# A change to a kernel

A Trainium2 kernel in Tile. Each change is traced through the code before it is run; then its result is given, and at the end why.

## The inputs

From the reference program:

~~~python
D_MODEL = 1024
BATCH = 1
SEQ = 2048
DEPTH = 2
N_MIXERS = 2
CONV_K = 4
EPS = 1e-6
M_INNER = 2 * D_MODEL
M_HEADS = 4
M_DV = M_INNER // M_HEADS
M_DK = M_DV // 2
M_CHUNK = 64
R_WIDTH = 3 * D_MODEL // 2
R_BLOCKS = 8
R_BS = R_WIDTH // R_BLOCKS
LRU_C = 8.0
N_A = (DEPTH + 1) // 2
N_B = DEPTH // 2
kernel_name = "hybrid_mlstm_rglru_trunk"
_drawn_inputs = setup_inputs
def setup_inputs(seed: int = 0) -> dict:
    key = jax.random.key(seed)
    ks = iter(jax.random.split(key, 32))
    nrm = lambda shape, scale: jax.random.normal(next(ks), shape, jnp.float32) * scale
    i_w = 3 * M_INNER + 2 * M_HEADS
    lam_u = jax.random.uniform(next(ks), (N_B, R_WIDTH), jnp.float32, 0.9, 0.999)
    sig = lam_u ** (1.0 / LRU_C)
    b_f = jnp.broadcast_to(jnp.linspace(3.0, 6.0, M_HEADS, dtype=jnp.float32), (N_A, M_HEADS))
    return {
        "x": nrm((BATCH, SEQ, D_MODEL), 1.0),
        "ln_g": 1.0 + nrm((DEPTH, D_MODEL), 0.05),
        "final_g": 1.0 + nrm((D_MODEL,), 0.05),
        "m_w_in": nrm((N_A, D_MODEL, i_w), D_MODEL ** -0.5),
        "m_conv_w": nrm((N_A, CONV_K, M_INNER), CONV_K ** -0.5),
        "m_conv_b": nrm((N_A, M_INNER), 0.02),
        "m_w_q": nrm((N_A, M_HEADS, M_DV, M_DK), M_DV ** -0.5),
        "m_w_k": nrm((N_A, M_HEADS, M_DV, M_DK), M_DV ** -0.5),
        "m_w_v": nrm((N_A, M_HEADS, M_DV, M_DV), M_DV ** -0.5),
        "m_b_i": nrm((N_A, M_HEADS), 0.1),
        "m_b_f": b_f + nrm((N_A, M_HEADS), 0.1),
        "m_norm_w": 1.0 + nrm((N_A, M_INNER), 0.05),
        "m_skip": 1.0 + nrm((N_A, M_INNER), 0.05),
        "m_w_out": nrm((N_A, M_INNER, D_MODEL), M_INNER ** -0.5),
        "r_w_in": nrm((N_B, D_MODEL, 2 * R_WIDTH), D_MODEL ** -0.5),
        "r_conv_w": nrm((N_B, CONV_K, R_WIDTH), CONV_K ** -0.5),
        "r_conv_b": nrm((N_B, R_WIDTH), 0.02),
        "r_w_a": nrm((N_B, R_BLOCKS, R_BS, R_BS), R_BS ** -0.5),
        "r_b_a": nrm((N_B, R_WIDTH), 0.02),
        "r_w_x": nrm((N_B, R_BLOCKS, R_BS, R_BS), R_BS ** -0.5),
        "r_b_x": nrm((N_B, R_WIDTH), 0.02),
        "r_lam": jnp.log(sig / (1.0 - sig)),
        "r_w_out": nrm((N_B, R_WIDTH, D_MODEL), R_WIDTH ** -0.5),
    }
def setup_inputs(seed=0):
    import zlib
    import numpy as np
    out = dict(_drawn_inputs(seed))
    spreads = {}
    factors = {'m_conv_b': 3.146,
     'm_b_i': 200.0,
     'm_skip': 3.378,
     'r_b_a': 52.608,
     'r_b_x': 23.994,
     'm_norm_w': 3.182}
    for name, (base, spread) in spreads.items():
        noise = np.random.default_rng([zlib.crc32(name.encode()), seed]).standard_normal(out[name].shape)
        drawn = base * np.exp(spread * noise) if base else spread * noise
        out[name] = __import__('jax').numpy.asarray(drawn.astype(out[name].dtype))
    for name, factor in factors.items():
        out[name] = (out[name] * factor).astype(out[name].dtype)
    return out
~~~

## The kernel

This version passes the check below. Parts that the changes do not touch are left out, as marked.

~~~python
from contextlib import ExitStack
import concourse.bass as bass
import concourse.tile as tile
from concourse import mybir
from concourse.masks import make_identity
F32 = mybir.dt.float32
F32R = mybir.dt.float32r
I32 = mybir.dt.int32
AF = mybir.ActivationFunctionType
ALU = mybir.AluOpType
PSUM = bass.MemoryType.PSUM
P = 128
T = 2048
DM = 1024
KD = DM // P
TB = 512
NTB = T // TB
NTC = T // P
H = 4
DV = 512
DK = 256
KV = DV // P
MI = H * DV
EPS = 1e-6
VEC = [("g0", 8), ("g1", 8), ("gf", 8), ("mcw", 64), ("mcb", 16), ("nw", 16), ("sk", 16),
       ("rcw", 48), ("rcb", 12), ("rba", 12), ("rbx", 12), ("lam", 12)]
VOFF = {}
_o = 0
for _n, _w in VEC:
    VOFF[_n] = _o
# ... lines 31 to 51 stand in the diff
        return self.rg.tile([P, 516], F32R, tag="wk", name=name, bufs=10)
    def psum(self, name):
        return self.pm.tile([P, 512], F32, tag="mm", name=name)
    def slot(self, w=512):
        return self.rg.tile([P, 2 * 516], F32R, tag="s", name="s")[:, 0:2 * w]
    def raw(self):
        return self.rg.tile([P, 516], F32, tag="raw", name="raw", bufs=8)[:, 0:512]
    def raws(self, src, names):
        out = {}
        for nm in names:
            out[nm] = self.raw()
            self.nc.sync.dma_start(out[nm], src[:, ("11", "21", "22", "12").index(nm)])
        return out
    def split(self, t, keep=None):
        w = t.shape[1]
        both = self.slot(w)
        hi, lo = both[:, 0:w], both[:, w:2 * w]
        self.K.split_into(hi, lo, t, "a", "v")
        if keep is not None:
            self.nc.gpsimd.dma_start(keep, both.bitcast(F32))
        return hi, lo
    def kept(self, keep, w=512):
        both = self.slot(w)
        self.nc.sync.dma_start(both.bitcast(F32), keep)
        return both[:, 0:w], both[:, w:2 * w]
    def weights(self, src, keep, again, part=None):
        if part == "early":
            A = self.raws(src, ("11", "12"))
            return {nm: self.split(A[nm]) for nm in A}
        out = {}
        if again:
            A = self.raws(src, ("22",) if part else ("11", "12", "22"))
# ... lines 84 to 89 left out
        A = self.raws(src, ("21", "22", "11", "12") if part else ("11", "21", "22", "12"))
        def comb(a, b, op):
            t = self.rg.tile([P, 516], F32, tag="sum", name="sum", bufs=3)[:, 0:512]
            self.nc.vector.tensor_tensor(t, a, b, op=op)
            return t
        if part is None:
            out["11"] = self.split(A["11"])
        s1 = comb(A["21"], A["22"], ALU.add)
        s2 = comb(s1, A["11"], ALU.subtract)
        out["s2"] = self.split(s2, keep[1])
        out["s3"] = self.split(comb(A["11"], A["21"], ALU.subtract), keep[2])
        if part is None:
            out["12"] = self.split(A["12"])
        out["s1"] = self.split(s1, keep[0])
        out["22"] = self.split(A["22"])
        out["s4"] = self.split(comb(A["12"], s2, ALU.subtract), keep[3])
        return out
    def invrms(self, acc):
        rc = self.rg.tile([P, 4], F32, tag="rc", name="rc", bufs=4)
        self.K.stats_sum(self.rg, self.pm, [acc], rc, "mm")
        return rc
    def rows(self, rc):
        pb = self.psum("rows")
        for c in range(4):
            self.nc.tensor.matmul(pb[:, c * P:(c + 1) * P], rc[:, c:c + 1].to_broadcast([P, P]), self.K.ident,
# ... lines 115 to 120 stand in the diff
        return self.places.pop((nm, j), None) or self.place(nm, j)
    def operand(self, nm, j, src, eng):
        hi, lo = (t[:, 0:TB] for t in self.take(nm, j))
        self.K.split_into(hi, lo, src, "a", eng)
        return hi, lo
    def scale(self, xs, rc, row=None, ks=range(KD)):
        pb = self.rows(rc) if rc is not None else row
        if row is not None and rc is not None:
            self.nc.scalar.copy(row, pb)
            pb = row
        for k in ks:
            self.nc.vector.scalar_tensor_tensor(xs[k], xs[k], self.K.v(self.gain, k), pb, op0=ALU.mult, op1=ALU.mult)
    def parts(self, U, xs, nm, eng):
# ... lines 134 to 139 stand in the diff
        return self.rg.tile([P, TB], F32, tag="x", name="x", bufs=8)
    def ahead(self):
        return [self.temp("t2", x, j) for x in "hl" for j in range(4)]
    def back(self, f, U, nm, j, eng):
        hi, lo = U[nm, j]
        eng.tensor_tensor(f, hi.bitcast(F32), lo.bitcast(F32), op=ALU.add)
    def backs(self, U):
        f1 = [self.temp("t1", "h", j) for j in range(4)]
        f2 = [self.temp("t4", "l", j) for j in range(4)]
        for j in range(4):
            self.back(f1[j], U, "u11", j, self.nc.vector)
            self.back(f2[j], U, "u21", j, self.nc.vector)
        return f1, f2
    def combos(self, U, xs, rc, fs, row=None, held=False):
        f1, f2 = fs
        v = self.nc.vector
        pb = self.rows(rc)
        if row is not None:
            self.nc.scalar.copy(row, pb)
            pb = row
        if held:
            us = [self.temp("t4", "l", j) for j in range(4)] + [self.temp("t1", "h", j) for j in range(4)]
        else:
            us = xs if row is not None else [self.x() for _ in range(KD)]
        for j in range(4):
            for k in (j, j + 4):
                v.scalar_tensor_tensor(us[k], xs[k], self.K.v(self.gain, k), pb, op0=ALU.mult, op1=ALU.mult)
            x12, x22 = us[j], us[j + 4]
            t = self.temp("t4", "h", j)
            v.tensor_tensor(t, x22, x12, op=ALU.subtract)
            U["t3", j] = self.operand("t3", j, t, "v")
            v.tensor_tensor(x12, x12, f1[j], op=ALU.subtract)
            v.tensor_tensor(f1[j], f1[j], t, op=ALU.add)
            U["t2", j] = self.operand("t2", j, f1[j], "v")
        for j in range(4):
            U["u22", j] = self.operand("u22", j, us[j + 4], "v")
            if held:
                us[j + 4] = f2[j]
            v.tensor_tensor(us[j + 4], f2[j], f1[j], op=ALU.subtract)
        for j in range(4):
            U["t1", j] = self.operand("t1", j, us[j], "v")
        for j in range(4):
            U["t4", j] = self.operand("t4", j, us[j + 4], "v")
    def product(self, ps, s, U, nm, first, last, resumed=None):
        hi, lo = s
# ... lines 185 to 188 left out
    def early(self, n, weights, U, out, mid=()):
        p1, late = [], None
        for i in range(n + 1):
            if i < n:
                W = weights(i)
                a = self.psum("pa")
                self.product(a, W["11"], U, "u11", True, True)
                p1.append(self.wk("p1")[:, 0:TB])
                with self.K.tc.high_priority():
                    self.nc.scalar.copy(p1[i], a)
            if late:
                self.product(late[1], late[0]["12"], U, "u21", False, True)
                out(i - 1)(0, 0, lambda d: self.nc.scalar.copy(d, late[1]))()
            late = W, a
            if i < len(mid) and mid[i]:
                mid[i]()
        return p1
    def group(self, W, U, out, mid={}, p1=None):
# ... lines 207 to 219 left out
        u2 = self.wk("u2")[:, 0:TB]
# ... lines 221 to 224 left out
        u3 = p1
# ... lines 226 to 240 left out
class Trunk:
    def __init__(self, ctx, tc, vecs, gbias):
        self.tc = tc
        self.nc = nc = tc.nc
        cp = ctx.enter_context(tc.tile_pool(name="const", bufs=1))
        self.cp = cp
        self.tail = []
        self.vec = cp.tile([P, NVEC], F32, name="vec")
        nc.sync.dma_start(self.vec, vecs)
        self.gb = cp.tile([64, 2], F32, name="gb")
        nc.sync.dma_start(self.gb, gbias)
        self.ident = cp.tile([P, P], F32, name="ident")
        make_identity(nc, self.ident)
        self.ones = cp.tile([P, 1], F32, name="ones")
        nc.vector.memset(self.ones, 1.0)
        self.one1 = cp.tile([1, 1], F32, name="one1")
        nc.vector.memset(self.one1, 1.0)
        self.mhalf = cp.tile([P, 4], F32, name="mhalf")
        nc.vector.memset(self.mhalf, -0.5)
        self.lc = cp.tile([P, 48], F32, name="lc")
        self.gT = cp.tile([P, 64], F32, name="gT")
        self.wlT = cp.tile([P, 64], F32, name="wlT")
        self.enT = cp.tile([P, 64], F32, name="enT")
        self.dl = cp.tile([P, 64], F32, name="dl")
# ... lines 265 to 271 left out
        nc.scalar.activation(le, le, AF.Exp, scale=-1.0)
# ... lines 273 to 285 left out
    def mm3(self, out, sh, sl, mh, ml, first, last, resumed=False):
        mm = self.nc.tensor.matmul
        mm(out, sh, mh, start=first, stop=False, skip_group_check=resumed)
        mm(out, sh, ml, start=False, stop=False, skip_group_check=resumed)
        mm(out, sl, mh, start=False, stop=last, skip_group_check=resumed)
    def log1p01(self, part, e, w):
        nc = self.nc
        r = e.shape[0]
        d, s, a = (part(r, w) for _ in range(3))
        nc.vector.tensor_scalar(d, e, 2.0, None, op0=ALU.add)
        nc.vector.reciprocal(d, d)
        nc.vector.tensor_tensor(s, e, d, op=ALU.mult)
        nc.vector.tensor_tensor(d, s, s, op=ALU.mult)
        co = [1.0 / (2 * k + 1) for k in range(9)]
        nc.vector.tensor_scalar(a, d, co[8], co[7], op0=ALU.mult, op1=ALU.add)
        for k in range(6, 0, -1):
            nc.vector.tensor_tensor(a, a, d, op=ALU.mult)
            nc.vector.tensor_scalar(a, a, co[k], None, op0=ALU.add)
        nc.vector.tensor_tensor(a, a, d, op=ALU.mult)
# ... lines 305 to 311 stand in the diff
            tp, rg, pm = S.tp, S.rg, S.pm
            wk, psum = S.wk, S.psum
            S.fix()
            G = tp.tile([P, 2, 64], F32, name="G")
            hist = tp.tile([P, 16, 3], F32, name="hist")
            nc.vector.memset(hist, 0.0)
            NE = 6
            first = [2 * m + 1 for m in range(NE)]
            middle = [("q", 0), ("s", 0), ("q", 1), ("s", 2), ("q", 2), ("s", 4), ("q", 3), ("s", 6)]
            middle += [("s", i) for i in (8, 10, 12, 14, 13, 15)]
            order = []
            for s in range(2):
                order += [(k, i, s) for k, i in [("early", i) for i in first[2 * s:]] + [("late", i) for i in first] + middle]
            ready = []
            def prefetch(n):
                while order and len(ready) < n + (order[0][0] == "early"):
                    kind, i, s = order.pop(0)
                    if kind == "q":
                        ready.append(q_weights(woq[i], D["wq"][i], s))
                    else:
                        ready.append(S.weights(wxz[i], D["wx"][i], s, None if kind == "s" else kind))
            def stream(n=2, ahead=True):
                if not ahead:
                    prefetch(n)
                with tc.high_priority():
                    prefetch(n)
                return ready.pop(0)
            def q_weights(src, keep, again):
                A, out = {}, {}
                for nm, q in (("11", 0), ("12", 3), ("21", 1), ("22", 2)):
                    if again and nm == "21":
                        continue
                    for kk in range(2):
                        A[nm, kk] = t = rg.tile([P, 516], F32, tag="raw", name="raw", bufs=8)
# ... lines 346 to 354 left out
                def comb(t, a, b, op):
                    nc.vector.tensor_tensor(t, a, b, op=op)
                    return t
                emit("11", both("11"))
                emit("12", both("12"))
                if again:
                    emit("s2")
                    emit("s3")
                    emit("22", both("22"))
                    emit("s1")
                    emit("s4")
                    return out
                s3 = []
                for kk in range(2):
                    s3.append(comb(rg.tile([P, 516], F32, tag="sum", name="sum", bufs=3), A["11", kk], A["21", kk],
                                   ALU.subtract))
                    comb(A["21", kk], A["21", kk], A["22", kk], ALU.add)
                    comb(A["11", kk], A["21", kk], A["11", kk], ALU.subtract)
                    comb(A["12", kk], A["12", kk], A["11", kk], ALU.subtract)
                emit("s2", both("11"))
                emit("s3", s3)
                emit("22", both("22"))
# ... lines 377 to 382 stand in the diff
                return xs
            def squares(xs, t1=False):
                acc = S.temp("t1", "l", 0) if t1 else wk("acc")[:, 0:TB]
                for k, x in enumerate(xs):
                    if k == 0:
                        nc.scalar.activation(acc, x, AF.Square)
                    else:
                        sq = S.temp("t1", "l", 1 + k % 3) if t1 else wk("sq")[:, 0:TB]
                        nc.scalar.activation(sq, x, AF.Square)
                        nc.vector.tensor_tensor(acc, acc, sq, op=ALU.add)
                return acc
            def load(b):
                xs = fetch([S.x() for _ in range(KD)], b)
                return xs, squares(xs)
            def ahead(b):
                return fetch(S.ahead(), b)
            def o_group(W, h, s, U):
                def product(banks, w, nm, first):
                    for c in range(4):
                        cs = slice(c * P, (c + 1) * P)
                        for j in range(4):
                            hi, lo = w[j // 2]
                            ns = slice(j % 2 * 258, j % 2 * 258 + 258)
                            uh, ul = U[nm, j]
                            self.mm3(banks[c][:, 0:258], uh[:, cs], ul[:, cs], hi[:, ns], lo[:, ns],
                                     first and j == 0, j == 3, not first)
                def banks(nm):
                    return [psum(nm) for _ in range(4)]
                def pair(ts, c):
                    return ts[c // 2][:, c % 2 * 258:c % 2 * 258 + 258]
# ... lines 413 to 417 left out
                def result(half, n, ps, base):
                    for c2 in range(2):
                        t = wk("os")
                        for c in (c2 * 2, c2 * 2 + 1):
# ... lines 422 to 424 left out
                            if base is None:
                                src = ps[c]
                            else:
                                nc.vector.tensor_tensor(d[:, 0:w], ps[c][:, 0:w], pair(base, c)[:, 0:w], op=ALU.add)
                                src = d
# ... lines 430 to 457 left out
            def xm_out(m2, s):
                prev = {}
                def out(mi, ni, put):
# ... lines 461 to 464 left out
                    def rest():
                        nc.vector.tensor_copy(x[:, 0:3], hist[:, m])
                        nc.vector.tensor_copy(hist[:, m], x[:, TB:TB + 3])
                        bs = slice(n * TB, (n + 1) * TB)
# ... lines 469 to 475 left out
            def z_out(m2, s):
                def out(mi, ni, put):
                    z = wk("z")[:, 0:TB]
                    self.tail.append(put(z))
                    def rest():
# ... lines 481 to 485 left out
            def out_of(i, s):
                return (z_out if i % 2 else xm_out)(i // 2, s)
            with tc.high_priority():
                xs, acc = load(0)
                prefetch(1)
                x1 = ahead(1)
                acc1 = squares(x1, True)
            pb = S.rows(S.invrms(acc))
            U = {}
            for k in range(KD):
                S.scale(xs, None, pb, (k,))
                nm = ("u11", "u21")[k // 4]
                U[nm, k % 4] = S.operand(nm, k % 4, xs[k], "v")
            ew = []
            for s in range(2):
                t = []
                def stat():
                    t[:] = [S.invrms(acc1), (xs[0:4], xs[4:8])]
                def norm():
                    S.combos(U, x1, *t, held=True)
                p1 = S.early(NE, lambda j: ew[j] if j < 2 * s else stream(1, s), U, lambda j: out_of(first[j], s),
                             ([] if s else [None, None]) + [stat, norm])
                for j, i in enumerate(first):
                    S.group(stream(), U, out_of(i, s), p1=p1[j])
# ... lines 510 to 515 stand in the diff
                            gates = self.gates(wk, pm, G, D)
                        continue
                    if s == 0 and j == 1:
                        lt = wk("lam")
                        parts = iter(range(8))
                        def lpart(r, w):
                            i = next(parts) * 64
                            return lt[0:r, i:i + w]
                        self.decay_rates(lpart)
                    next(gates, None)
                    if s == 0 and j == 5:
                        xs, acc = load(2)
                    if s or j < len(middle) - 1:
                        n2 = {}
                        if s == 0 and j == len(middle) - 3:
                            rc = []
                            n2 = {"t2": lambda: rc.append(S.invrms(acc)), "t1": lambda: S.scale(xs, rc[0])}
                        S.group(W, U, out_of(i, s), n2)
                        continue
                    V, n1 = {}, []
                    with tc.high_priority():
                        er = [S.raws(wxz[i], ("11", "12")) for i in first[0:2]]
# ... lines 538 to 545 left out
                    U = V
                    x1, acc1 = n1[0:KD], n1[KD]
# ... lines 548 to 572 left out
        nc.scalar.activation(e, e, AF.Exp, scale=-1.0)
# ... lines 574 to 600 left out
        dec, en, wl, nq = t("gdec"), t("gen"), t("gwl"), t("gnq", 1)
        nc.scalar.activation(dec, Q, AF.Exp, bias=mp, scale=-1.0)
        nc.vector.tensor_tensor(en, F, Q, op=ALU.add)
        nc.scalar.activation(en, en, AF.Exp, scale=-1.0)
        nc.vector.tensor_scalar(nq, Q[:, P - 1:P], -1.0, None, op0=ALU.mult)
        nc.scalar.activation(wl, g, AF.Exp, bias=nq)
# ... lines 607 to 616 left out
    def split_into(self, hi, lo, src, hi_eng, lo_eng):
        nc = self.nc
        if hi_eng == "a":
            a = nc.scalar.copy(hi, src)
        else:
            a = nc.vector.tensor_copy(hi, src)
        b = (nc.gpsimd if lo_eng == "p" else nc.vector).tensor_tensor(lo, src, hi.bitcast(F32), op=ALU.subtract)
        return a, b
# ... lines 625 to 630 left out
    def phase_a2(self, wq, wk, wv, D):
        tc, nc = self.tc, self.nc
        BL = 256
        NB = T // BL
        with ExitStack() as ctx:
            wp = ctx.enter_context(tc.tile_pool(name="w2", bufs=1, reuse_waits="tile"))
            xp = ctx.enter_context(tc.tile_pool(name="x2", bufs=1, reuse_waits="tile"))
            lp = ctx.enter_context(tc.tile_pool(name="l2", bufs=2, reuse_waits="tile"))
            ob = ctx.enter_context(tc.tile_pool(name="o2", bufs=1, reuse_waits="tile"))
            sp = ctx.enter_context(tc.tile_pool(name="s2", bufs=1, reuse_waits="tile"))
            va = ctx.enter_context(tc.tile_pool(name="v2", bufs=1, reuse_waits="tile"))
            dp = ctx.enter_context(tc.tile_pool(name="d2", bufs=2, reuse_waits="tile"))
            pk = ctx.enter_context(tc.tile_pool(name="psK", bufs=1, space=PSUM, reuse_waits="tile"))
            pr = ctx.enter_context(tc.tile_pool(name="psR", bufs=4, space=PSUM, reuse_waits="tile"))
            p1 = ctx.enter_context(tc.tile_pool(name="psS", bufs=1, space=PSUM, reuse_waits="tile"))
# ... lines 646 to 672 left out
                        w[nm] = (pool.tile([P, KV, 256], F32R, tag=nm + "wh", name=nm + "wh"),
                                 pool.tile([P, KV, 256], F32R, tag=nm + "wl", name=nm + "wl"))
# ... lines 675 to 853 left out
            def norm(h, b, S):
                rs = S["rs"]
                return [nc.scalar.activation(hn, hn, AF.Identity, bias=rs[:, 1, c:c + 1], scale=rs[:, 0, c:c + 1])
                        for c, hn in enumerate(S["hh"])]
# ... lines 858 to 876 left out
            S, steps = project(*blocks[0])
# ... lines 878 to 881 left out
            late = None
            for i, (h, b) in enumerate(blocks):
# ... lines 884 to 901 left out
                late = (h, b, S)
# ... lines 903 to 905 left out
            finish(*late)
    def stats_sum(self, pool, psp, sums, rc, tag):
        nc = self.nc
        ps = psp.tile([P, 512], F32, tag=tag, name="ssum")
        for c in range(4):
            for i, a in enumerate(sums):
# ... lines 912 to 914 left out
        nc.vector.tensor_scalar(x, ps[:, 0:4], 1.0 / DM, EPS, op0=ALU.mult, op1=ALU.add)
# ... lines 916 to 920 left out
            nc.tensor.matmul(pb[:, c * P:(c + 1) * P], rc[:, c:c + 1].to_broadcast([P, P]), self.ident,
                             start=True, stop=True)
        return pb
    def phase_b(self, xT, wout, rwin, rgate, rwout, D, outT):
        self.phase_b1(xT, wout, rwin, D)
        self.phase_b2(rgate, rwout, D, outT)
    def phase_b1(self, xT, wout, rwin, D):
# ... lines 928 to 943 stand in the diff
                with tc.high_priority():
# ... lines 945 to 1032 stand in the diff
            def xr_out(m2, s):
                def out(mi, ni, put):
                    m, n = m2 * 2 + mi, s * 2 + ni
                    x = wk("xr")
                    put(x[:, 3:3 + TB])
                    def rest():
                        nc.vector.tensor_copy(x[:, 0:3], hist[:, m])
                        nc.vector.tensor_copy(hist[:, m], x[:, TB:TB + 3])
                        c = wk("xc")[:, 0:TB]
                        self.conv(c, x, "rcw", "rcb", m)
                        nc.gpsimd.dma_start(D["xr"][m, :, n * TB:(n + 1) * TB], c)
                    return rest
                return out
            def g_out(m2, s):
                def out(mi, ni, put):
                    m, n = m2 * 2 + mi, s * 2 + ni
                    g = wk("g")[:, 0:TB]
                    end = s == 1 and m2 == NG - 1
# ... lines 1051 to 1053 left out
                    if end and (mi, ni) != (0, 0):
                        self.tail.append(a)
                    def rest():
                        a = nc.scalar.activation(g, g, AF.Silu)
                        if end and (mi, ni) != (0, 0):
                            self.tail.append(a)
                        nc.gpsimd.dma_start(D["g"][m, :, n * TB:(n + 1) * TB], g)
                    return rest
# ... lines 1062 to 1102 stand in the diff
        with ExitStack() as ctx:
            gp = ctx.enter_context(tc.tile_pool(name="g4", bufs=2, reuse_waits="tile"))
            tp = ctx.enter_context(tc.tile_pool(name="t4", bufs=2, reuse_waits="tile"))
            wp = ctx.enter_context(tc.tile_pool(name="w4", bufs=4, reuse_waits="tile"))
            pm = ctx.enter_context(tc.tile_pool(name="psB", bufs=8, space=PSUM, reuse_waits="tile"))
            steps = []
            lag = 5
            for t in range(8 * NTB + lag):
                if t < 8 * NTB:
                    steps.append(("g", t // 8, t % 8))
                if t >= lag:
                    steps += [("r", (t - lag) // 8, (t - lag) % 8 * 3 + i) for i in range(3)]
            order = list(steps)
            ready = []
            def fetch(kind, b, i):
                m = 896 if kind == "g" else 512
                pool = gp if kind == "g" else wp
                keep = D["gw" if kind == "g" else "ow"][i]
                if b > 0:
                    both = pool.tile([P, 2 * m], F32R, tag="w" + kind, name="w" + kind)
                    nc.sync.dma_start(both.bitcast(F32), keep)
                    return both[:, 0:m], both[:, m:2 * m]
                raw = pool.tile([P, m], F32, tag="wr" + kind, name="wr", bufs=2)
# ... lines 1126 to 1139 left out
            def kept(n):
                while len(stores) > n:
                    keep, both = stores.pop(0)
                    nc.gpsimd.dma_start(keep, both.bitcast(F32))
# ... lines 1144 to 1150 left out
            def psum(name):
                return pm.tile([P, TB], F32, tag="mm", name=name)
# ... lines 1153 to 1158 left out
            def load(b, p):
                c = tp.tile([P, 3, TB], F32, tag="xc", name="xc", bufs=4)
                hi = tp.tile([P, 3, TB], F32R, tag="xch", name="xch")
                lo = tp.tile([P, 3, TB], F32R, tag="xcl", name="xcl")
                src = D["xr"][p * 3:p * 3 + 3, :, b * TB:(b + 1) * TB]
                nc.sync.dma_start(c, src.rearrange("k p t -> p k t"))
                if b == 0 and p == 0:
                    for t in range(3):
                        self.first += self.split_into(hi[:, t], lo[:, t], c[:, t], "a", "v")
                else:
                    self.split_into(hi, lo, c, "a", "v")
                return c, hi, lo
            def gates(b, p, xs, ys):
                R = tp.tile([P, 3, TB], F32, tag="R", name="R")
                A = tp.tile([P, 3, TB], F32, tag="A", name="A")
# ... lines 1174 to 1207 left out
                hi = tp.tile([P, 3, TB], F32R, tag="yh", name="yh", bufs=4)
                lo = tp.tile([P, 3, TB], F32R, tag="yl", name="yl", bufs=4)
# ... lines 1210 to 1247 left out
                            sacc = tp.tile([P, TB], F32, tag="sacc", name="sacc", bufs=1)
                            nc.scalar.activation(sacc, x, AF.Square)
                        else:
                            sq = tp.tile([P, TB], F32, tag="sq", name="sq")
# ... lines 1252 to 1287 left out
def host(inputs):
# ... lines 1289 to 1302 left out
    wr = w[:, 2 * MI:3 * MI].reshape(2, 2, 2, P, H, 2, 256)
# ... lines 1304 to 1314 left out
    for n in "qkv":
        w = f["m_w_" + n][0]
        o["w" + n] = np.ascontiguousarray(w.reshape(H, KV, P, -1).transpose(0, 2, 1, 3))
    o["wout"] = np.ascontiguousarray(f["m_w_out"][0].reshape(16, P, DM))
# ... lines 1319 to 1324 left out
        for nm in ("r_w_a", "r_w_x"):
# ... lines 1326 to 1330 left out
                    rg[p, :, i] = m[ti * P:(ti + 1) * P, to * P:(to + 1) * P]
                    i += 1
    o["rgate"] = rg.reshape(4, P, 1792)
    o["gbias"] = np.stack([np.repeat(f["m_b_i"][0], 16), np.repeat(f["m_b_f"][0], 16)], axis=1)
    return o
def trunk_kernel(tc, xT, woq, wxz, wq, wk, wv, wout, rwin, rgate, rwout, vecs, gbias, outT):
    with ExitStack() as ctx:
        K = Trunk(ctx, tc, vecs, gbias)
# ... lines 1339 to 1348 stand in the diff
def kernel(**inputs):
    import numpy as _np
    import concourse.bacc as _bacc
    import concourse.tile as _tile
    from concourse import mybir as _mybir
    from concourse.bass_utils import run_bass_kernel_spmd as _run
    laid = host(inputs)
    nc = _bacc.Bacc("TRN2", target_bir_lowering=False, num_devices=1)
    arrays, args = {}, []
    for name in _INS:
        a = _np.ascontiguousarray(laid[name])
        arrays[f"in_{name}_dram"] = a
        args.append(nc.dram_tensor(f"in_{name}_dram", a.shape, _mybir.dt.from_np(a.dtype), kind="ExternalInput").ap())
    args.append(nc.dram_tensor("out_0_dram", (KD, P, T), F32, kind="ExternalOutput").ap())
# ... lines 1363 to 1367 left out
~~~

## The check

Each version is built for the chip and then run in the instruction-level simulator with its race detector on. The run must end, and the outputs must be finite and agree with the reference within bounds. A version can fail by a data race, a semaphore race, a deadlock, NaN or inf, wrong values, a read of memory that it has not written, or a refusal by the build. The simulator fills memory that was never written with NaN and refuses most reads of bytes that still belong to an earlier tile. Tile gives a tile its slot at its first write; tiles of one tag take their slots in the order in which the code first writes them, while other ready work may be reordered; a deadlock over slots is found when the kernel is built.

## Change 1, to the kernel above

~~~diff
--- before.py
+++ after.py
@@ -31,21 +31,22 @@
     _o += _w
 NVEC = _o
 class Slab:
-    def __init__(self, K, ctx, gain):
-        self.K, self.nc, self.gain = K, K.nc, gain
+    def __init__(self, K, ctx, gain, paired=False):
+        self.K, self.nc, self.gain, self.paired = K, K.nc, gain, paired
+        self.other = {}
+        if paired:
+            self.ta = ctx.enter_context(K.tc.tile_pool(name="ta" + gain, bufs=1, reuse_waits="tile"))
         tc = K.tc
         self.tp = ctx.enter_context(tc.tile_pool(name="tp" + gain, bufs=1, reuse_waits="tile"))
         self.rg = ctx.enter_context(tc.tile_pool(name="rg" + gain, bufs=8, reuse_waits="tile"))
         self.pm = ctx.enter_context(tc.tile_pool(name="ps" + gain, bufs=8, space=PSUM, reuse_waits="tile"))
         self.places = {}
-    def fix(self, spare=0):
-        self.spare = []
+    def fix(self):
         for nm in ("u11", "t2", "t3", "u21", "t1", "t4", "u22"):
             for j in range(4):
-                if nm == "t1" and j < spare:
-                    self.spare += [self.tp.tile([P, TB], F32, tag=f"{nm}{x}{j}", name="spare") for x in "hl"]
-                else:
-                    self.places[nm, j] = self.place(nm, j)
+                self.places[nm, j] = self.place(nm, j)
+    def pair(self, nm, j, dtype=F32):
+        return (self.ta if nm in ("t3", "u22", "t1") else self.tp).tile([P, 2 * TB], dtype, tag=f"{nm}{j}", name=f"{nm}{j}")
     def wk(self, name):
         return self.rg.tile([P, 516], F32, tag="wk", name=name, bufs=10)
     def wkr(self, name):
@@ -115,6 +116,10 @@
                              start=True, stop=True)
         return pb
     def place(self, nm, j):
+        if self.paired:
+            self.other.pop((nm, j), None)
+            t = self.pair(nm, j, F32R)
+            return t[:, 0:TB], t[:, TB:2 * TB]
         n = 516 if nm == "t3" else TB
         return tuple(self.tp.tile([P, n], F32R, tag=f"{nm}{x}{j}", name=f"{nm}{x}{j}") for x in "hl")
     def take(self, nm, j):
@@ -134,6 +139,11 @@
         for j in range(4):
             U[nm, j] = self.operand(nm, j, xs[j], eng)
     def temp(self, nm, x, j):
+        if self.paired:
+            if (nm, j) not in self.other:
+                t = self.pair(nm, j)
+                self.other[nm, j] = {"h": t[:, 0:TB], "l": t[:, TB:2 * TB]}
+            return self.other[nm, j].pop(x)
         self.places.pop((nm, j), None)
         return self.tp.tile([P, 516 if nm == "t3" else TB], F32, tag=f"{nm}{x}{j}", name="temp")[:, 0:TB]
     def x(self):
@@ -305,7 +315,7 @@
         nc.vector.scalar_tensor_tensor(a, a, 1.0, s, op0=ALU.add, op1=ALU.mult)
         nc.vector.tensor_scalar(a, a, 2.0, None, op0=ALU.mult)
         return a
-    def phase_a1(self, xT, woq, wxz, D):
+    def phase_a1(self, xT, woq, wxz, wout, D):
         tc, nc = self.tc, self.nc
         with ExitStack() as ctx:
             S = Slab(self, ctx, "g0")
@@ -377,6 +387,19 @@
                 emit("s1", both("21"))
                 emit("s4", both("12"))
                 return out
+            def wout_sums(k):
+                A = {}
+                for nm, kk, c in (("11", k, 0), ("21", k, 512), ("22", k + 8, 512), ("12", k + 8, 0)):
+                    A[nm] = S.x()
+                    nc.sync.dma_start(A[nm], wout[kk, :, c:c + 512])
+                def comb(out, a, b, op):
+                    nc.vector.tensor_tensor(A[out], A[a], A[b], op=op)
+                comb("22", "21", "22", ALU.add)
+                comb("21", "11", "21", ALU.subtract)
+                comb("11", "22", "11", ALU.subtract)
+                comb("12", "12", "11", ALU.subtract)
+                for nm, i in (("22", 0), ("11", 1), ("21", 2), ("12", 3)):
+                    S.split(A[nm], D["ws"][i, k])
             def fetch(xs, b):
                 for k, x in enumerate(xs):
                     nc.sync.dma_start(x, xT[k, :, b * TB:(b + 1) * TB])
@@ -510,6 +533,8 @@
                 gates = iter(())
                 for j, (kind, i) in enumerate(middle):
                     W = stream()
+                    if s == 1 and j < 8:
+                        wout_sums(j)
                     if kind == "q":
                         o_group(W, i, s, U)
                         if i == H - 1 and s == 1:
@@ -928,16 +953,20 @@
         tc, nc = self.tc, self.nc
         NG = 6
         with ExitStack() as ctx:
-            S = Slab(self, ctx, "g1")
+            S = Slab(self, ctx, "g1", True)
             tp, rg, wk, psum = S.tp, S.rg, S.wk, S.psum
-            S.fix(1)
             hist = tp.tile([P, 2 * NG, 3], F32, name="hist")
             nc.vector.memset(hist, 0.0)
-            order = [("w", k, 0) for _ in range(NTB) for k in range(16)]
-            alternate = [0, 1, NG, 2, NG + 1, 3, NG + 2, 4, NG + 3, 5, NG + 4, NG + 5]
-            order += [("s", i, 0) for i in alternate]
+            steps = (("u11", "11"), ("t2", "s2"), ("u21", "12"), ("t3", "s3"), ("t1", "s1"), ("t4", "22"), ("u22", "s4"))
+            order = [("w", (nm, k), s) for s in range(2) for _, nm in steps for k in range(8)]
             first = [NG + i for i in range(NG - 1)]
-            rest = [0, 1, 2, 3, 4, 5, NG + 5]
+            order += [(kind, i, 0) for kind in ("early",) for i in first]
+            alternate = []
+            for i, g in enumerate(first):
+                alternate += [("late", g), ("s", i)]
+            alternate += [("s", NG - 1), ("s", 2 * NG - 1)]
+            order += [(kind, i, 0) for kind, i in alternate]
+            rest = [0, 1, 2, 3, 4, 5, 2 * NG - 1]
             order += [("early", i, 1) for i in first[2:]] + [("late", i, 1) for i in first] + [("s", i, 1) for i in rest]
             ready = []
             def stream(n=2):
@@ -945,88 +974,119 @@
                     while order and len(ready) < n + (order[0][0] == "early"):
                         kind, i, s = order.pop(0)
                         if kind == "w":
-                            ready.append(w_weights(wout[i]))
+                            ready.append(w_weights(*i))
                         else:
                             ready.append(S.weights(rwin[i], D["wr"][i], s, None if kind == "s" else kind))
                 return ready.pop(0)
-            def w_weights(src):
-                out = []
-                for q in range(2):
-                    r = S.raw()
-                    nc.sync.dma_start(r, src[:, q * 512:(q + 1) * 512])
-                    out.append(S.split(r))
-                return out
-            ahead = [(b, k) for b in range(NTB) for k in range(16)]
+            def w_weights(nm, k):
+                if nm[0] == "s":
+                    return S.kept(D["ws"][int(nm[1]) - 1, k])
+                r = S.raw()
+                nc.sync.dma_start(r, wout[k + 8 * (nm[1] == "2"), :, 512 * (nm[0] == "2"):512 * (nm[0] == "2") + 512])
+                return S.split(r)
+            homes = ({"12": "t4", "11": "t3", "21": "t2", "22": "t1"}, {"11": "t4", "22": "t3", "12": "t2", "21": "t1"})
+            X = {}
+            def y_load(s, q, eng):
+                a, c = int(q[0]) - 1, int(q[1]) - 1
+                bs = slice((s * 2 + c) * TB, (s * 2 + c + 1) * TB)
+                for j in range(4):
+                    X[s, q, j] = t = S.pair(homes[s][q], j)
+                    k = a * 8 + j * 2
+                    eng.dma_start(t.rearrange("p (k n) -> p k n", k=2), D["y"][k:k + 2, :, bs].rearrange("k p n -> p k n"))
+            ahead = [(s, nm, k) for s in range(2) for nm, _ in steps for k in range(8)]
             ys = []
             def get_y():
                 with tc.high_priority():
                     while ahead and len(ys) < 3:
-                        b, k = ahead.pop(0)
-                        y = wk("y")[:, 0:TB]
-                        (nc.sync if b == 0 and k < 3 else nc.gpsimd).dma_start(y, D["y"][k, :, b * TB:(b + 1) * TB])
-                        hi, lo = S.wkr("yh")[:, 0:TB], S.wkr("yl")[:, 0:TB]
-                        a = self.split_into(hi, lo, y, "a" if (b, k) == (0, 0) else "v", "v")
-                        if (b, k) == (0, 0):
+                        s, nm, k = ahead.pop(0)
+                        j = k // 2
+                        def into(q, a, b, op):
+                            nc.vector.tensor_tensor(X[s, q, j], X[s, a, j], X[s, b, j], op=op)
+                        if k % 2 == 0 and nm == "t2":
+                            into("12", "22", "12", ALU.subtract)
+                            into("11", "11", "12", ALU.add)
+                        elif k % 2 == 0 and nm == "t1":
+                            into("12", "22", "11", ALU.subtract)
+                        elif k % 2 == 0 and nm == "t4":
+                            into("21", "21", "11", ALU.subtract)
+                        q = {"u11": "11", "t2": "11", "u21": "21", "t3": "12", "t1": "12", "t4": "21", "u22": "22"}[nm]
+                        src = X[s, q, j][:, k % 2 * TB:(k % 2 + 1) * TB]
+                        t = S.pair("u22", k % 4, F32R)
+                        hi, lo = t[:, 0:TB], t[:, TB:2 * TB]
+                        a = self.split_into(hi, lo, src, "a", "v")
+                        if (s, nm, k) == (0, "u11", 0):
                             self.order(a, self.tail)
                         ys.append((hi, lo))
                 return ys.pop(0)
-            def x1_out(b, sacc, prev):
-                bs = slice(b * TB, (b + 1) * TB)
-                def column(m, k, w, y):
-                    wh, wl = w[m // 4]
-                    ms = slice(m % 4 * P, (m % 4 + 1) * P)
-                    self.mm3(acc[m], wh[:, ms], wl[:, ms], y[0], y[1], k == 0, k == 15)
-                if prev is not None:
-                    rcs[prev] = S.invrms(saccs[prev])
-                acc = [psum("acc") for _ in range(KD - 1)]
-                late = []
-                held = []
-                for k in range(16):
-                    y = get_y()
-                    w = stream(3)
-                    late.append((k, w, y))
-                    if b == 0 and k < 2:
-                        held.append((k, w, y))
-                        if k < 1:
-                            continue
-                        for ms in ((0, 1, 2, 3), (4, 5, 6)):
-                            for kk, ww, yy in held:
-                                for m in ms:
-                                    column(m, kk, ww, yy)
-                    else:
-                        for m in range(KD - 1):
-                            column(m, k, w, y)
-                    if prev is not None and k == 0:
-                        xs = load(prev)
-                        if prev == 0:
+            saccs = {}
+            def put_x1(n, half, m, adds):
+                b = n
+                x = S.x()
+                nc.sync.dma_start(x, xT[half * 4 + m, :, b * TB:(b + 1) * TB])
+                for t in adds:
+                    nc.vector.tensor_tensor(x, x, t, op=ALU.add)
+                nc.gpsimd.dma_start(D["x1"][half * 4 + m, :, b * TB:(b + 1) * TB], x)
+                if b not in saccs:
+                    saccs[b] = row("sacc")
+                    nc.scalar.activation(saccs[b], x, AF.Square)
+                else:
+                    sq = wk("sq")[:, 0:TB]
+                    nc.scalar.activation(sq, x, AF.Square)
+                    nc.vector.tensor_tensor(saccs[b], saccs[b], sq, op=ALU.add)
+            def x1_slab(s):
+                banks, u2, u3 = {}, [], []
+                for i, (nm, _) in enumerate(steps):
+                    bank = {"u11": "a", "u21": "a", "t2": "b", "t3": "c", "t4": "c", "t1": "d", "u22": "d"}[nm]
+                    again = bank in banks
+                    if not again:
+                        banks[bank] = [psum("p" + bank) for _ in range(4)]
+                    acc = banks[bank]
+                    for k in range(8):
+                        uh, ul = get_y()
+                        wh, wl = stream(3)
+                        for m in range(4):
+                            ms = slice(m * P, (m + 1) * P)
+                            self.mm3(acc[m], wh[:, ms], wl[:, ms], uh, ul, not again and k == 0, k == 7, again)
+                        if s == 0 and nm == "u11" and k == 0:
+                            y_load(0, "21", nc.gpsimd)
+                        if s == 0 and nm == "t4" and k == 2:
+                            y_load(1, "11", nc.gpsimd)
+                        if s == 0 and nm == "t4" and k == 4:
+                            y_load(1, "22", nc.gpsimd)
+                        if s == 0 and nm == "u22" and k == 1:
+                            y_load(1, "12", nc.gpsimd)
+                        if s == 1 and nm == "u11" and k == 1:
+                            y_load(1, "21", nc.gpsimd)
+                        if s == 1 and nm == "u21" and k == 1:
+                            for b in range(2):
+                                rcs[b] = S.invrms(saccs[b])
+                            xs = load(0)
                             S.scale(xs, rcs[0], row("row"))
                             S.parts(U, xs[0:4], "u11", "v")
                             S.parts(U, xs[4:8], "u21", "v")
+                        if s == 1 and nm == "t4" and k == 1:
+                            x1.extend(load(1, True))
+                    for m in range(4):
+                        if nm == "u11":
+                            u2.append(wk("u2")[:, 0:TB])
+                            nc.scalar.copy(u2[m], acc[m])
+                        elif nm == "t2":
+                            nc.vector.tensor_tensor(u2[m], u2[m], acc[m], op=ALU.add)
+                        elif nm == "u21":
+                            put_x1(s * 2, 0, m, [acc[m]])
+                        elif nm == "t3":
+                            u3.append(wk("u3")[:, 0:TB])
+                            nc.vector.tensor_tensor(u3[m], u2[m], acc[m], op=ALU.add)
+                        elif nm == "t1":
+                            put_x1(s * 2 + 1, 1, m, [acc[m], u3[m]])
+                        elif nm == "t4":
+                            put_x1(s * 2, 1, m, [acc[m], u2[m]])
                         else:
-                            S.combos(U, xs, rcs[1], S.backs(U), row("row"))
-                        continue
-                    if b == 3 and k == 4:
-                        rcs[2] = S.invrms(saccs[2])
-                    if len(acc) < KD:
-                        acc.append(psum("acc"))
-                    for kk, ww, yy in late:
-                        column(KD - 1, kk, ww, yy)
-                    late = []
-                for m in range(KD):
-                    x = S.x()
-                    nc.sync.dma_start(x, xT[m, :, bs])
-                    nc.vector.tensor_tensor(x, x, acc[m], op=ALU.add)
-                    nc.gpsimd.dma_start(D["x1"][m, :, bs], x)
-                    if m == 0:
-                        nc.scalar.activation(sacc, x, AF.Square)
-                    else:
-                        sq = S.temp("t2", "hl"[m % 2], m // 2) if b < 2 else wk("sq")[:, 0:TB]
-                        nc.scalar.activation(sq, x, AF.Square)
-                        nc.vector.tensor_tensor(sacc, sacc, sq, op=ALU.add)
+                            put_x1(s * 2 + 1, 0, m, [acc[m], u2[m]])
             def row(name):
                 return rg.tile([P, 516], F32, tag="sum", name=name, bufs=3)[:, 0:TB]
-            def load(b):
-                xs = S.ahead() if b == 3 else [S.x() for _ in range(KD)]
+            def load(b, away=False):
+                xs = S.ahead() if away else [S.x() for _ in range(KD)]
                 for m, x in enumerate(xs):
                     nc.sync.dma_start(x, D["x1"][m, :, b * TB:(b + 1) * TB])
                 return xs
@@ -1062,41 +1122,47 @@
                 return out
             def out_of(i, s):
                 return g_out(i - NG, s) if i >= NG else xr_out(i, s)
-            U, rcs = {}, {}
-            saccs = {}
-            for b in range(NTB):
-                saccs[b] = S.spare[b] if b < 2 else row("sacc") if b == 2 else wk("sacc")[:, 0:TB]
-                x1_out(b, saccs[b], b - 2 if b >= 2 else None)
+            U, rcs, x1 = {}, {}, []
+            with tc.high_priority():
+                y_load(0, "11", nc.sync)
+            y_load(0, "22", nc.gpsimd)
+            y_load(0, "12", nc.gpsimd)
             for s in range(2):
+                x1_slab(s)
+            for s in range(2):
+                def norm():
+                    S.combos(U, x1, rcs[s * 2 + 1], S.backs(U))
+                p1 = S.early(len(first), lambda j: ew[j] if j < 2 * s else stream(1), U, lambda j: out_of(first[j], s), (norm,))
+                p1 = dict(zip(first, p1))
                 if s == 1:
-                    def norm():
-                        S.combos(U, x1, rcs[3], S.backs(U))
-                    p1 = S.early(len(first), lambda j: ew[j] if j < 2 else stream(1), U, lambda j: out_of(first[j], 1),
-                                 (norm,))
-                    for j, i in enumerate(first):
-                        S.group(stream(), U, out_of(i, 1), p1=p1[j])
-                for j, i in enumerate(rest if s else alternate):
+                    for i in first:
+                        S.group(stream(), U, out_of(i, 1), p1=p1[i])
+                    for i in rest:
+                        S.group(stream(), U, out_of(i, 1))
+                    continue
+                for j, (kind, i) in enumerate(alternate):
                     W = stream()
-                    if s == 0 and j == 1:
-                        rcs[3] = S.invrms(saccs[3])
-                    if s == 0 and j == 8:
+                    if j == 1:
+                        for b in (2, 3):
+                            rcs[b] = S.invrms(saccs[b])
+                    if j == 8:
                         xs = load(2)
-                    if s or j < 11:
-                        S.group(W, U, out_of(i, s), {"t1": lambda: S.scale(xs, rcs[2])} if s == 0 and j == 10 else {})
+                    if j < 11:
+                        S.group(W, U, out_of(i, s), {"t1": lambda: S.scale(xs, rcs[2])} if j == 10 else {},
+                                p1.get(i) if kind == "late" else None)
                         continue
-                    V, ew = {}, []
+                    V, ew, x3 = {}, [], []
                     with tc.high_priority():
                         er = [S.raws(rwin[i], ("11", "12")) for i in first[0:2]]
                     def after_t2():
                         S.parts(V, xs[0:4], "u11", "v")
-                        x1.extend(load(3))
+                        x3.extend(load(3, True))
                     def after_u21():
                         for e, r in enumerate(er):
                             ew.append({nm: S.operand("t3", e * 2 + q, r[nm], "v") for q, nm in enumerate(r)})
                         S.parts(V, xs[4:8], "u21", "v")
-                    x1 = []
                     S.group(W, U, out_of(i, s), {"t2": after_t2, "u21": after_u21})
-                    U = V
+                    U, x1 = V, x3
     def phase_b2(self, rgate, rwout, D, outT):
         tc, nc = self.tc, self.nc
         NT = 12
@@ -1339,10 +1405,10 @@
         D = {}
         for n, shape in (("o", [NTC, P, MI]), ("xm", [16, P, T]), ("xc", [16, P, T]), ("sz", [16, P, T]),
                          ("y", [16, P, T]), ("x1", [KD, P, T]), ("xr", [12, P, T]), ("g", [12, P, T]), ("q", [64, P]), ("dec", [64, P]), ("wx", [16, 4, P, 1024]),
-                         ("wq", [H, 4, 2, P, 1032]), ("wr", [12, 4, P, 1024]),
+                         ("wq", [H, 4, 2, P, 1032]), ("wr", [12, 4, P, 1024]), ("ws", [4, 8, P, 1024]),
                          ("gw", [8, P, 1792]), ("ow", [24, P, 1024])):
             D[n] = tc.dram_tile(shape, F32, name="d_" + n)
-        K.phase_a1(xT, woq, wxz, D)
+        K.phase_a1(xT, woq, wxz, wout, D)
         K.phase_a2(wq, wk, wv, D)
         K.phase_b(xT, wout, rwin, rgate, rwout, D, outT)
 _INS = ["xT", "woq", "wxz", "wq", "wk", "wv", "wout", "rwin", "rgate", "rwout", "vecs", "gbias"]
~~~

### Trace

1. Hunks in order.
- `Slab`: `paired` flag, new pool `ta`, one [P,1024] tile per (nm, j) through `pair`; `fix` loses its spares.
- `place`/`temp`: paired versions over the same tags, with a dictionary `other`.
- `phase_a1`: takes `wout`; `wout_sums(k)` uses four `x` tiles, splits them and stores to `D["ws"]`, called for j < 8 at s == 1.
- `phase_b1`: x1 becomes a seven-product scheme over `steps`. y blocks live in the t1..t4 homes, operands in tag `u22`, banks a..d in tag `mm`, u2/u3/sq in `wk`, all saccs in `row("sacc")` (tag `sum`, bufs=3).
- Schedule after x1: `early` for both s, `alternate` with late/s kinds, `invrms` of blocks 2 and 3 at j == 1.
- `D["ws"]` of [4,8,P,1024] and the call signature.

2. Stored sums. `comb("22","21","22",ADD)` gives s1 = A21+A22. `"21"` becomes A11-A21 = s3, `"11"` becomes s1-A11 = s2, `"12"` becomes A12-s2 = s4. The stores are indices 0,1,2,3 = s1,s2,s3,s4, and `w_weights` reads `int(nm[1]) - 1`. The block names agree: "12" is row k+8, column 0 in both places. Writes occur for k = 0..7 before phase b1 reads them. The `x` tiles are free by then: at s == 1 xs was last used by `norm` inside `early`.

3. Right-hand sums. At t2: "12" = B22-B12 = T3, "11" = B11+T3 = T2. At t1: "12" = B22-T2 = T1. At t4: "21" = B21-T2. Uses: u11 precedes the overwrite of "11", and t3 precedes the overwrite of "12". Signs hold.

4. Outputs. Bank a holds P1, is copied to u2, then adds P2: block (0, first token). u2 = P1+P6; u3 = u2+P7. Bank c = P7, later plus A22(B21-T2), with u2: half 1, first token. Bank d = P5 with u3: half 1, second token; then plus s4·B22 with u2: half 0, second token. All four match the product. A resumed bank has `first` False, and its `has_written` bits remain set, since no new `first_mm` in that bank clears them (the Trainium skill, PSUM page). Each acc[m] has its own bank. Peak is a plus b = 8 banks; b is evacuated before c is needed.

5. Is a y home overwritten early? `get_y` runs three items deep, so at t4, k=4, item k=6 (the last t2 read, j=3) is already emitted before `y_load(1,"22")` into t3. "11" goes to t4 after T1's last read; "12" goes to t2 at u22 k=1, after t4 k=7; "21" goes to t1 at s=1 u11 k=1, after u22 k=7. x1 goes to t2 at s=1 t4, after T1 of slab 1 is read at t1. Closed.

6. Space in b1, bytes per partition of the printed tiles, before padding: ta 12·4096 = 49152; tp 16·4096 = 65536; wk 20640; s 33024; raw 16512; x 16384; sum 6192; hist 144; rc 64; printed constants 2688. Sum 210336 against about 208 KiB. The earlier t/u tags were 98304+16512 = 114816 before padding, now 114688, so the change lowers the total whatever the left-out constants are.

7. Tag `wk`, 10 slots: u2 four, u3 four, sq the rest. All eight coexist only from t3 to t1, leaving two for sq. Free slots are taken from a pool, so this does not block.

8. Tag `sum`, 3 slots. Can the saccs starve it? In slab 0, saccs[0] (u21) and saccs[1] (t1) hold two. In slab 1 at u21 k=1, `rcs[b] = S.invrms(saccs[b])` reads both and `row("row")` takes the third; the first two are released by those reads and the third by the scale. After slab 1's u21, saccs[2] takes one slot, and after its t1, saccs[3] takes another. Both stay live until `for b in (2, 3): rcs[b] = S.invrms(saccs[b])` at `j == 1` of `alternate`.

9. Which `sum` tiles come between? `early` weights at s = 0 return after two splits and need none. The next entry is ("late", first[0]), not `again`, so it runs `s1 = comb(...)`, `s2 = comb(s1, A["11"], ...)`, then `comb(A["11"], A["21"])`. It is emitted no later than the `stream()` of j == 0, after both saccs have been written in code order. s1 takes the third slot. s2 needs a fourth.

10. Can s1 be released first? Its last reader is `out["s1"] = self.split(s1, keep[0])`, and that split's tile of tag `s` is first written after those of s2 and s3, in code order. It therefore waits for s2. No.

11. Can the `invrms` of blocks 2 and 3 be moved ahead? `stats_sum` first writes an `mm` tile `ssum`. Tiles of one tag are first written in code order, and `S.group` of j == 0 precedes it with its own `mm` tiles. That group has p1 given, so it needs only s2, s3, s1, "22" and s4. "22" too is split after s2 in tag `s`. Lines 207 to 219 of `group` are left out, but whatever bank it opens first needs one of these weights, all behind s2. So ssum waits for the group, the group for s2, s2 for a `sum` slot, and the slot for ssum.

12. Does a priority context or a separate buffer break this? `high_priority` moves ready work but not first writes within a tag. The replaced code kept saccs[3] in `wk`, and read saccs[2] inside x1 of block 3, so at most one slot was held. Now two are held across a consumer that needs three at once (s1, s2 and the s3 difference). Nothing printed releases either.

13. Forecast: the arithmetic, homes, banks and space close. The cycle over tag `sum` is certain on every schedule and is found while the kernel is built, before any value is computed. A deadlock over slots is expected.

Verdict before the run: it deadlocks (chance of passing: 5 in 100).

### Result

The version deadlocked.

~~~text
DeadlockException: Deadlock detected!
Tile sum_21528 (needed by I-21529, InstTensorTensor from kernel.py::94) is waiting for a slot of tag 'sum' (without tag= or offset=, a tile's tag is its name) of pool 'rgg1' (bufs=3); all of that tag's slots are held by sacc_20488, sacc_20815, sum_21526.
Tile raw_21672 (needed by I-21673, InstDMACopy from kernel.py::64) is waiting for a slot of tag 'raw' (without tag= or offset=, a tile's tag is its name) of pool 'rgg1' (bufs=8); all of that tag's slots are held by raw_21518, raw_21520, raw_21522, raw_21524, raw_21553, raw_21555, raw_21557, raw_21559.
Tile t20_23285 (needed by I-23289, InstDMACopy from kernel.py::1091) is waiting for a slot of tag 't20' (without tag= or offset=, a tile's tag is its name) of pool 'tpg1' (bufs=1); all of that tag's slots are held by t20_21282.
Tile t21_23286 (needed by I-23290, InstDMACopy from kernel.py::1091) is waiting for a slot of tag 't21' (without tag= or offset=, a tile's tag is its name) of pool 'tpg1' (bufs=1); all of that tag's slots are held by t21_21293.
Tile t22_23287 (needed by I-23291, InstDMACopy from kernel.py::1091) is waiting for a slot of tag 't22' (without tag= or offset=, a tile's tag is its name) of pool 'tpg1' (bufs=1); all of that tag's slots are held by t22_21304.
Tile t23_23288 (needed by I-23292, InstDMACopy from kernel.py::1091) is waiting for a slot of tag 't23' (without tag= or offset=, a tile's tag is its name) of pool 'tpg1' (bufs=1); all of that tag's slots are held by t23_21315.
If the tiles on a line above must be live at the same time, raise bufs= for their tag or give some of them another tag.
  line 1429, in kernel: with _tile.TileContext(nc) as tc:
~~~

## Trying a fix

Step 9 names it: `sacc_20488` and `sacc_20815` are blocks 2 and 3, `sum_21526` is `s1`, and `sum_21528` at line 94 is `s2`. Reading both sums before the first late weights, straight after `x1_slab`, empties their slots without enlarging `sum`.

~~~diff
--- before.py
+++ after.py
@@ -1130,4 +1130,6 @@
             for s in range(2):
                 x1_slab(s)
+            for b in (2, 3):
+                rcs[b] = S.invrms(saccs[b])
             for s in range(2):
                 def norm():
@@ -1143,7 +1145,4 @@
                 for j, (kind, i) in enumerate(alternate):
                     W = stream()
-                    if j == 1:
-                        for b in (2, 3):
-                            rcs[b] = S.invrms(saccs[b])
                     if j == 8:
                         xs = load(2)
~~~

Both `ssum` tiles now precede the `pa` tiles in tag `mm` and depend only on finished x1 blocks, so all three `sum` slots are free for the late weights. Four `rc` tiles fit `bufs=4`, and no space is added. The remaining risk is what the deadlock hid: five `p1` tiles among ten `wk` slots in `alternate`, and the values of the seven-product scheme. A pass is likely. Chance of passing: 80 in 100.

The patched version passed the check.

The run confirms that reading both sums ahead of the late weights removes the deadlock, and no second fault appeared in the check; the patched version was not run on a chip. The patch cures the fault and keeps the seven-product scheme and the stored sums whole.

## Why change 1 failed

Tiles of one tag are first written in code order, and a slot comes free only after its tile's last use; the check's description states the first rule, and the message shows the second at work in its list of holders. So the instruction that reads a statistic must not itself wait for work that needs the statistic's slot. The old code held up to two `sum` slots during x1, but neither had to wait for the three-tile sums to come free: its first weights of kind `"s"` make these, and in code order they come after the read of `saccs[2]` at `k == 4`, which needs none of them, while `saccs[3]` stood in `wk`.

On a chip. The build stops while the instructions are being ordered, so no program exists and nothing reaches a chip.

The trace in hindsight. Steps 8 to 11 decided it, and the message agrees with them on the tag and its holders.

Step 12 is false in "at most one slot was held". In the replaced block 3, `saccs[2]` and `row("row")` were both in `sum` from k == 0, with `saccs[2]` read at k == 4, so two were held. Neither had to wait for the three-tile combs to come free.

Step 11 said that lines of `group` are left out, and argued for whichever bank opens first, since each of that group's weights stands behind s2. The terms listed in step 6 add to 210336, before padding. The passing run of the patched version bears out the homes and block arithmetic of steps 2 to 5.

To carry over. When a change keeps tiles live in a small shared tag, count those still live when a routine takes several tiles of that tag at once. If the slots do not suffice, check that what frees the live tiles does not wait for that routine, whether through data or through the first-write order of another tag.
